# A change to a kernel

A Trainium2 kernel in raw Bass. Each change is traced through the code before it is run; then its result is given, and at the end why.

## The inputs

From the reference program:

~~~python
D_MODEL = 1024
BATCH = 1
SEQ = 256
DEPTH = 2
CHUNK = 64
Q_BLOCK = 128
EPS = 1e-6
POOL_WIDTH = D_MODEL // 4
POOL_WINDOWS = (2, 4, 8, 16)
POOL_GROUPS = len(POOL_WINDOWS)
POOL_GROUP_DIM = POOL_WIDTH // POOL_GROUPS
FOX_HEAD_DIM = 64
FOX_WIDTH = D_MODEL - POOL_WIDTH
FOX_HEADS = FOX_WIDTH // FOX_HEAD_DIM
SB_WIDTH = D_MODEL // 2
SB_HEAD_DIM = 64
SB_HEADS = SB_WIDTH // SB_HEAD_DIM
MLSTM_WIDTH = D_MODEL - SB_WIDTH
MLSTM_HEADS = 4
MLSTM_HEAD_DIM = MLSTM_WIDTH // MLSTM_HEADS
CONV_WIDTH = 4
D_FF = 7 * D_MODEL // 2
N_EXPERTS = 8
TOP_K = 2
EXPERT_ROWS = 128
EVEN_IN = POOL_WIDTH + 3 * FOX_WIDTH + FOX_HEADS
ODD_IN = 3 * SB_WIDTH + 4 * MLSTM_WIDTH + 2 * MLSTM_HEADS
kernel_name = 'hybrid_pool_fox_stickbreak_mlstm_moe_trunk'
F32 = jnp.float32
_drawn_inputs = setup_inputs
def setup_inputs(seed: int = 0) -> dict:
    key = jax.random.key(seed)
    ks = jax.random.split(key, 24)
    n_even = (DEPTH + 1) // 2
    n_odd = DEPTH // 2
    def dense(k, shape, fan_in):
        return jax.random.normal(k, shape, F32) * fan_in ** -0.5
    def gain(k, shape):
        return 1.0 + 0.1 * jax.random.normal(k, shape, F32)
    return {
        'x': jax.random.normal(ks[0], (BATCH, SEQ, D_MODEL), F32),
        'norm_mix_g': gain(ks[1], (DEPTH, D_MODEL)),
        'norm_ffn_g': gain(ks[2], (DEPTH, D_MODEL)),
        'norm_final_g': gain(ks[3], (D_MODEL,)),
        'ev_w_in': dense(ks[4], (n_even, D_MODEL, EVEN_IN), D_MODEL),
        'ev_b_forget': jax.random.uniform(ks[5], (n_even, FOX_HEADS), F32, 1.0, 6.0),
        'ev_pool_w': dense(ks[6], (n_even, POOL_GROUPS, POOL_GROUP_DIM, POOL_GROUP_DIM), POOL_GROUP_DIM),
        'ev_pool_scale': gain(ks[7], (n_even, POOL_WIDTH)),
        'ev_w_out': dense(ks[8], (n_even, D_MODEL, D_MODEL), D_MODEL),
        'ffn_w_gate': dense(ks[9], (n_even, D_MODEL, D_FF), D_MODEL),
        'ffn_w_up': dense(ks[10], (n_even, D_MODEL, D_FF), D_MODEL),
        'ffn_w_down': dense(ks[11], (n_even, D_FF, D_MODEL), D_FF),
        'od_w_in': dense(ks[12], (n_odd, D_MODEL, ODD_IN), D_MODEL),
        'od_b_igate': 0.1 * jax.random.normal(ks[13], (n_odd, MLSTM_HEADS), F32),
        'od_b_fgate': jax.random.uniform(ks[14], (n_odd, MLSTM_HEADS), F32, 3.0, 6.0),
        'od_conv_w': dense(ks[15], (n_odd, CONV_WIDTH, 2 * MLSTM_WIDTH), CONV_WIDTH),
        'od_head_norm_g': gain(ks[16], (n_odd, MLSTM_HEADS, MLSTM_HEAD_DIM)),
        'od_w_out': dense(ks[17], (n_odd, D_MODEL, D_MODEL), D_MODEL),
        'moe_w_router': dense(ks[18], (n_odd, D_MODEL, N_EXPERTS), D_MODEL),
        'moe_w_gate': dense(ks[19], (n_odd, N_EXPERTS, D_MODEL, D_FF), D_MODEL),
        'moe_w_up': dense(ks[20], (n_odd, N_EXPERTS, D_MODEL, D_FF), D_MODEL),
        'moe_w_down': dense(ks[21], (n_odd, N_EXPERTS, D_FF, D_MODEL), D_FF),
    }
def setup_inputs(seed=0):
    import zlib
    import numpy as np
    out = dict(_drawn_inputs(seed))
    spreads = {}
    factors = {'od_b_igate': 200.0}
    for name, (base, spread) in spreads.items():
        noise = np.random.default_rng([zlib.crc32(name.encode()), seed]).standard_normal(out[name].shape)
        drawn = base * np.exp(spread * noise) if base else spread * noise
        out[name] = __import__('jax').numpy.asarray(drawn.astype(out[name].dtype))
    for name, factor in factors.items():
        out[name] = (out[name] * factor).astype(out[name].dtype)
    return out
~~~

## The kernel

This version passes the check below. Parts that the changes do not touch are left out, as marked.

~~~python
from contextlib import ExitStack
import numpy as np
import concourse.bass as bass
from concourse import mybir
F32 = mybir.dt.float32
F32R = mybir.dt.float32r
I32 = mybir.dt.int32
ALU = mybir.AluOpType
ACT = mybir.ActivationFunctionType
AX = mybir.AxisListType.X
P = 128
SEQ = 256
T = SEQ // P
DM = 1024
DK = DM // P
# ... lines 16 to 18 left out
HD = 64
# ... lines 20 to 22 left out
TAPS = 4
# ... lines 24 to 26 left out
NE = 8
GRP = 32
NG = 3
SLOTS = NG * GRP
NQ = P // GRP
NOVER = (2 * SEQ) // (SLOTS + 1)
NITEM = NE + NOVER
# ... lines 34 to 43 left out
N_FFN = N_WO0 + WO_PIECES
# ... lines 45 to 48 left out
PARTS = ((0, 2048), (2048, 1536))
WIDTHS = tuple(width // NQ for _, width in PARTS)
# ... lines 51 to 103 left out
    def fill(self, name, bank, signals=1):
        self.count[bank] += 1
        self.signals[bank] += signals
        self.uses[name] = (bank, self.count[bank], self.signals[bank])
# ... lines 108 to 125 left out
FFN_ORDER = []
# ... lines 127 to 131 left out
def ends_a_fill(key):
    kind, c, h = key
# ... lines 134 to 136 left out
FFN_COUNTED = [k for k in FFN_ORDER if ends_a_fill(k) is None]
EXPERT_ORDER = [(kind, part, k) for part in range(len(PARTS)) for kind in "gu" for k in range(DK)]
# ... lines 139 to 141 left out
def piece_size(key):
    kind, part, _ = key
    return PIECE if kind == "d" else PARTS[part][1]
def ends_a_product(key):
    kind, part, k = key
# ... lines 147 to 149 left out
def ring_places():
    at, turn, places = 0, 0, []
    for key in EXPERT_ORDER:
        if at == RING:
            at, turn = 0, turn + 1
        assert at + piece_size(key) <= RING
        places.append((turn, at))
        at += piece_size(key)
# ... lines 158 to 164 left out
    before = (turn - 1) % TURNS
# ... lines 166 to 168 left out
DN = DM // NQ
# ... lines 170 to 173 left out
FIRST_ROWS = [rows for k in range(0, DK + 2, 2) for rows in ((0, k), (1, k - 2), (1, k - 1)) if 0 <= rows[1] < DK]
def plan_banks():
    banks = Banks()
# ... lines 177 to 243 left out
    for k in range(DK):
        banks.fill(("gather", 0, k), NG + k % NG)
    for k in range(DK):
        banks.fill(("gather", 1, k), 6 + k % 2)
    before = list(banks.count), list(banks.signals)
    for half in range(2):
        banks.fill(("sgt", half), 7)
    for part in range(len(PARTS)):
        for r in range(NG):
            banks.fill(("mg", part, r), r, NQ)
            banks.fill(("mu", part, r), NG + r, NQ)
    for r in range(NG):
        banks.fill(("md", r), DOWN_BANKS[r], NQ)
    for q in range(NQ):
        banks.fill(("mc", q), NG + q)
    per_item = [[a - b for a, b in zip(*pair)] for pair in zip((banks.count, banks.signals), before)]
    return banks.uses, *per_item
def build_trunk(nc, x_d, w, cst_d, out_d):
    uses, bank_fills_per_item, bank_signals_per_item = plan_banks()
    with ExitStack() as ctx:
        def sb(name, shape, dt=F32):
            return ctx.enter_context(nc.sbuf_tensor(name, shape, dt))
        def sem(name):
            return ctx.enter_context(nc.semaphore(name))
        bank = [ctx.enter_context(nc.psum_tensor(f"bank{b}", [P, 512], F32)) for b in range(8)]
# ... lines 269 to 276 left out
        expert_used = [sem(f"expert_used{q}") for q in range(NQ)]
        def ps(use):
            return bank[uses[use][0]][:, :]
        def filled(use, item=0):
            b, _, n = uses[use]
            return s_filled[b], n + item * bank_signals_per_item[b]
        def drained(use, item=0):
            b, n, _ = uses[use]
            return s_drained[b], n + item * bank_fills_per_item[b]
# ... lines 286 to 289 left out
        def open_bank(pe, use, item=0):
# ... lines 291 to 303 left out
        hn = sb("hn", [P, T, DM])
# ... lines 305 to 308 left out
        g_row = sb("g_row", [P, DM])
# ... lines 310 to 319 left out
        rstd = sb("rstd", [P, 5, T])
# ... lines 321 to 359 left out
        ml_h = hn[:, :, 0:512]
        ml_o = hn[:, :, 512:1024]
        xg_all, xg, m_act_t, sel, sel_q, sgt = layout(
            arena, (NE, DK, SLOTS), (DK, SLOTS), (NG, D_FF // P, GRP), (T, SLOTS), (T, NQ * SLOTS), (NG, SEQ))
        assert taken[0] <= ARENA and T * NE * SLOTS <= NG * D_FF // P * GRP
        m_silu, m_act, y_e = layout(expert_rows, (NG, 512), (NG, 512), (NG, DN))
# ... lines 366 to 371 left out
        (r_log, r_cmp, r_eq, r_rank, r_sel, r_max, r_e, r_sum, r_gate, r_pos, r_cnt, r_over, r_more, r_oc, r_pick,
         r_nth, r_prod, pos_i, gate_i, r_eidf) = layout(
            s_cols, (T, NE), (T * NE, NE), (T * NE, NE), (T, NE), (T, NE), (T, 1), (T, NE), (T, 1), (T, NE),
            (T, NE), (T, NE), (NE,), (NE,), (NE,), (NEXTRA, NE), (NEXTRA, NE), (NEXTRA * T, NE), (NITEM + 1, T),
            (NITEM + 1, T), (1 + NEXTRA,))
# ... lines 377 to 436 left out
        mh_inv = sem("mh_inv")
        mh_rstd = sem("mh_rstd")
        md_ready = sem("md_ready")
        r_in = sem("r_in")
        r_exp = sem("r_exp")
# ... lines 442 to 448 stand in the diff
            return (n + RAW_FIRST) % RAW
        def piece(buf, n, rows):
            return buf[:, raw_slot(n) if buf is raw else n % SPLITS, :].rearrange("p (k f) -> p k f", k=rows)
        def raw_landed(n):
            slot, turn = raw_slot(n), (n + RAW_FIRST) // RAW
            return raw_full[slot], 16 * (turn + (slot >= RAW_FIRST))
        def used(n):
# ... lines 456 to 464 left out
            key = FFN_ORDER[n - N_FFN]
            fill = ends_a_fill(key)
            if fill is not None:
                return filled(fill)
            return ffn_piece_used, FFN_COUNTED.index(key) + 1
        def split_done(n):
            return split_ready, n + 1
        def product(key):
            kind, part, _ = key
            return ("md", DOWN_ORDER[-1]) if kind == "d" else ("m" + kind, part, NG - 1)
        def expert_landed(j, item):
            return expert_full[j % FULLS], 16 * (j // FULLS + 1) + item * (16 * EXPERT_PIECES // FULLS)
        def wait_expert_used(eng, j, item):
            key = EXPERT_ORDER[j]
            if ends_a_product(key):
                eng.wait_ge(*filled(product(key), item))
            else:
                pieces = len(EXPERT_COUNTED) * item + EXPERT_COUNTED.index(key) + 1
                if not isinstance(item, int):
                    pieces = nc.sync.snap(pieces)
                for q in range(NQ):
# ... lines 486 to 495 left out
        class Steps:
            def __init__(self, eng, s):
                self.eng, self.s, self.n = eng, s, 0
            def mark(self, ins):
                self.n += 1
                ins.then_inc(self.s, 1)
# ... lines 502 to 504 left out
            def done(self, ins):
                self.wait(self.mark(ins))
        def job_target(job):
# ... lines 508 to 510 left out
            cols = slice(idx * SEQ, (idx + 1) * SEQ)
            if what == "a":
                return pool_a, 1.0, pairs
            if what == "v":
                return fv[:, :, cols], 1.0, pairs
            if what == "sv":
                return sv[:, :, cols], 1.0, pairs
            if what == "mo":
                return ml_o[:, :, cols], 1.0, pairs
# ... lines 520 to 527 left out
        def _(sp):
            def load(n, src):
                if n >= RAW:
                    sp.wait_ge(*split_done(n - RAW))
                sp.dma_start(piece(raw, n, src.shape[1]), src).then_inc(raw_full[raw_slot(n)], 16)
# ... lines 533 to 544 left out
            def expert_piece(wt, j):
                kind, part, k = EXPERT_ORDER[j]
                dst = ring[:, PLACES[j][1]:PLACES[j][1] + piece_size(EXPERT_ORDER[j])]
                if kind == "d":
                    first = PARTS[part][0] // P + 2 * k
                    return dst.rearrange("p (k f) -> p k f", k=2), columns(wt, 0, first, first + 2, DM)
                return dst.rearrange("p (k f) -> p k f", k=1), columns(wt, PARTS[part][0], k, k + 1, PARTS[part][1])
            def load_expert(wt, j):
                dst, src = expert_piece(wt[EXPERT_ORDER[j][0]], j)
                sp.dma_start(dst, src).then_inc(expert_full[j % FULLS], 16)
            def first_turn(expert, held_by):
                wt = {kind: expert_weights(kind, expert) for kind in "gu"}
                for j in range(FIRST_TURN):
                    wait_expert_used(sp, held_before(j), held_by)
                    load_expert(wt, j)
            def later_turns(item, expert):
                wt = {kind: expert_weights(kind, expert) for kind in "gud"}
                for j in range(FIRST_TURN, EXPERT_PIECES):
                    wait_expert_used(sp, held_before(j), item)
                    if EXPERT_ORDER[j] == ("d", 0, 0) and not isinstance(item, int):
                        sp.sem_inc(down_begun, 1)
                    load_expert(wt, j)
            for t in range(T):
                sp.dma_start(x[:, t, :], x_d[0, t * P:(t + 1) * P, :]).then_inc(x_loaded, 16)
            sp.dma_start(cst[:, :], cst_d[:, 0:C_BAND]).then_inc(cst_loaded, 16)
            for name, col, width, src_col in (("ev_w_in", S_F, FOX_H, EVEN_PIECES * SEQ),
                                              ("od_w_in", S_M, 2 * ML_H, ODD_PIECES * SEQ),
                                              ("moe_w_router", S_R, NE, 0)):
                sp.dma_start(w_small[:, :, col:col + width], columns(w[name][0], src_col, width=width)).then_inc(
# ... lines 574 to 584 left out
            for j in range(FIRST_TURN):
                if j < RAW:
                    sp.wait_ge(*split_done(N_MOE - RAW + j))
                elif j == RAW:
                    sp.wait_ge(*used(N_MOE - 1))
                load_expert(wt, j)
            for item in range(NE):
                later_turns(item, item)
                if item + 1 < NE:
                    first_turn(item + 1, item)
# ... lines 595 to 608 stand in the diff
            def transposes_of_norm(j):
                for t in range(T):
                    for i in range(4):
                        if t == 0:
                            open_bank(pe, ("norm", j, i))
                        if i % 2 == 0:
                            pe.wait_ge(hn_ready, 2 * T * j + 2 * t + i // 2 + 1)
                        for c in range(2):
                            last = nc.tensor.transpose(
                                ps(("norm", j, i))[:, (c * T + t) * P:(c * T + t + 1) * P],
                                hn[:, t, (2 * i + c) * P:(2 * i + c + 1) * P], ident)
# ... lines 620 to 625 left out
            def project(stage, n, jobs, base):
# ... lines 627 to 630 left out
                for c in range(2):
                    for k in range(DK):
                        out = ps(use)[:, c * SEQ:(c + 1) * SEQ]
                        half = slice(c * P, (c + 1) * P)
                        first, final = k == 0, k == DK - 1
                        if jobs[n][0] == "T":
                            last = mm3(out, wh[:, k, half], wl[:, k, half], ht_h[:, k, :], ht_l[:, k, :], first, final)
                        else:
                            last = mm3(out, ht_h[:, k, half], ht_l[:, k, half], wh[:, k, :], wl[:, k, :], first, final)
                last.then_inc(fill_sem(use), 1)
            def small_projection(use, col, width, j):
                rows = use + "_rows"
                open_bank(pe, rows)
                pe.wait_ge(ws_ready, 1)
                for k in range(DK):
                    if k % 2 == 0:
                        pe.wait_ge(*drained(("norm", j, k // 2)))
                    last = mm3(ps(rows)[0:width, 0:SEQ], ws_h[:, k, col:col + width], ws_l[:, k, col:col + width],
                               ht_h[:, k, :], ht_l[:, k, :], k == 0, k == DK - 1)
                last.then_inc(fill_sem(rows), 1)
# ... lines 651 to 663 left out
            def output_piece(layer, base, j, tiles=(0, 1)):
                pe.wait_ge(*split_done(base + j))
                wh, wl = piece(high, base + j, 2), piece(low, base + j, 2)
                for n in range(2 * tiles[0], 2 * tiles[-1] + 2):
                    t, cols = n // 2, slice(n % 2 * 512, n % 2 * 512 + 512)
# ... lines 669 to 671 left out
                    for k in range(2):
                        last = mm3(ps(use), mix_h[:, 2 * j + k, t * P:(t + 1) * P],
                                   mix_l[:, 2 * j + k, t * P:(t + 1) * P], wh[:, k, cols], wl[:, k, cols],
# ... lines 675 to 685 left out
            def pool_windows(g2):
                use = ("pool", g2)
                open_bank(pe, use)
                for g in range(2):
                    grp = 2 * g2 + g
                    o = ps(use)[g * HD:(g + 1) * HD, :]
                    cols = slice(grp * HD, (grp + 1) * HD)
                    mm(o[:, 0:P], pool_a[:, 0, cols], bands[:, 3 * grp, :], start=True, stop=True)
                    mm(o[:, P:2 * P], pool_a[:, 0, cols], bands[:, 3 * grp + 1, :], start=True, stop=False)
                    last = mm(o[:, P:2 * P], pool_a[:, 1, cols], bands[:, 3 * grp + 2, :], start=False, stop=True)
# ... lines 696 to 705 left out
            def fox(h):
                if h < FOX_H:
                    use = ("fox_s", h)
                    rows_h = slice((h % 2) * HD, (h % 2 + 1) * HD)
# ... lines 710 to 771 left out
            def ffn_gate_up(n, kind, c, h):
                g = 0 if kind == "g" else 1
                wh, wl = piece(high, n, DK), piece(low, n, DK)
                for j in (2 * h, 2 * h + 1):
# ... lines 776 to 778 left out
                    cols = slice((j % 2) * P, (j % 2 + 1) * P)
                    for k in range(DK):
                        if (g, c, j) == (0, 0, 0) and k % 2 == 0:
                            pe.wait_ge(*drained(("norm", 1, k // 2)))
                        last = mm3(ps(use)[:, g * SEQ:(g + 1) * SEQ], wh[:, k, cols], wl[:, k, cols], ht_h[:, k, :],
# ... lines 784 to 787 left out
            def ffn_down(n, c, h, quarters=range(4)):
                wh, wl = piece(high, n, 2), piece(low, n, 2)
                pe.wait_ge(fact_ready, 4 * c + 2 * h + 2)
                for q in quarters:
                    t, cols = q // 2, slice(q % 2 * 512, q % 2 * 512 + 512)
                    if c == 0 and h == 0:
                        open_bank(pe, ("fdown", q))
                    for k in range(2):
                        a = (c % 2) * 4 + 2 * h + k
                        last = mm3(ps(("fdown", q)), f_act_h[:, a, t * P:(t + 1) * P], f_act_l[:, a, t * P:(t + 1) * P],
                                   wh[:, k, cols], wl[:, k, cols], c == 0 and h == 0 and k == 0,
# ... lines 799 to 802 left out
            for j, key in enumerate(FFN_ORDER[:-2]):
                kind, c, h = key
                pe.wait_ge(*split_done(N_FFN + j))
                last = ffn_down(N_FFN + j, c, h) if kind == "d" else ffn_gate_up(N_FFN + j, kind, c, h)
                if key in FFN_COUNTED:
# ... lines 808 to 834 left out
            def stick_breaking(h):
                if h < SB_H:
                    use = ("sb_z", h)
                    rows_h = slice((h % 2) * HD, (h % 2 + 1) * HD)
# ... lines 839 to 925 left out
            mm(rk[:, 2 * NE:3 * NE], ones, r_sel[:, 0, :], start=True, stop=False)
            mm(rk[:, 2 * NE:3 * NE], ones, r_sel[:, 1, :], start=False, stop=True).then_inc(fill_sem("rank"), 1)
            def expert_gate_up(j, item):
                key = EXPERT_ORDER[j]
                kind, part, k = key
# ... lines 931 to 937 stand in the diff
                    if k == 0:
                        open_bank(pe, use, item)
                    for q in range(NQ):
                        ins = mm(ps(use)[q * GRP:(q + 1) * GRP, 0:width], rows[:, k, r * GRP:(r + 1) * GRP],
                                 weights[:, q, :, :], start=k == 0, stop=k == DK - 1)
                        if k == DK - 1:
                            ins.then_inc(fill_sem(use), 1)
                        elif r == NG - 1:
                            ins.then_inc(expert_used[q], 1)
            def expert_down(j, item):
                key = EXPERT_ORDER[j]
                _, part, m = key
                at = PLACES[j][1]
                first = PARTS[part][0] // P + 2 * m
                ends = ends_a_product(key)
                pe.wait_ge(*expert_landed(j, item))
                for r in DOWN_ORDER:
# ... lines 955 to 957 left out
                    for c in range(2):
                        for q in range(NQ):
                            ins = mm(ps(use)[q * GRP:(q + 1) * GRP, 0:DN], m_act_t[:, r, first + c, :],
                                     ring[:, at + c * DM + q * DN:at + c * DM + (q + 1) * DN],
                                     start=j == 4 * DK and c == 0, stop=ends and c == 1)
                            if ends and c:
                                ins.then_inc(fill_sem(use), 1)
                            elif c and r == DOWN_ORDER[-1]:
                                ins.then_inc(expert_used[q], 1)
# ... lines 967 to 974 left out
            def gather(half, k):
                use = ("gather", half, k)
                open_bank(pe, use)
                for t in range(T):
                    for part in (hn_h, hn_l):
                        last = mm(ps(use)[:, 0:GATHERED], part[:, t, k * P:(k + 1) * P],
                                  sel_all[:, t, half * GATHERED:(half + 1) * GATHERED],
                                  start=t == 0 and part is hn_h, stop=t == T - 1 and part is hn_l)
                last.then_inc(fill_sem(use), 1)
            def combine(item):
                for r in DOWN_ORDER:
                    pe.wait_ge(*drained(("md", r), item))
                for half in range(2):
                    pe.wait_ge(*drained(("sgt", half), item))
                for t in range(T):
                    for r in range(NG):
                        for q in range(NQ):
                            use = ("mc", q)
                            if t == 0 and r == 0:
                                open_bank(pe, use, item)
                            rows = slice(q * GRP, (q + 1) * GRP)
                            last = mm(ps(use)[:, t * DN:(t + 1) * DN], sgt[rows, r, t * P:(t + 1) * P], y_e[rows, r, :],
                                      start=r == 0, stop=r == NG - 1)
                            if t == T - 1 and r == NG - 1:
                                last.then_inc(fill_sem(use), 1)
            def expert_item(item, first=False):
                for j, key in enumerate(EXPERT_ORDER):
                    kind, part, k = key
                    if first and j < DK:
                        if k + 2 < DK:
                            gather(0, k + 2)
                        pe.wait_ge(*drained(("gather", 0, k)))
                    if kind == "d":
                        if key == ("d", 0, 0):
                            pe.wait_ge(turned_ready, 2 * NG * item + NG)
                        if key == ("d", 1, 0):
                            pe.wait_ge(turned_ready, 2 * NG * item + 2 * NG)
                        expert_down(j, item)
                    else:
# ... lines 1014 to 1020 stand in the diff
                        turned_selection(0, item)
                    if key == ("u", 0, 3):
                        turned_selection(1, item)
            def gather_extra(item):
                pe.wait_ge(over_sel_ready, item - NE + 1)
                pe.wait_ge(*drained(("md", 1), item - 1))
                for half in range(2):
                    if half:
                        pe.wait_ge(over_xg_ready, 2 * (item - NE) + half)
                    for k in range(4):
                        for t in range(T):
                            last = mm(bank[7][:, k * SLOTS:(k + 1) * SLOTS],
                                      hn[:, t, (half * 4 + k) * P:(half * 4 + k + 1) * P], sel[:, t, :],
                                      start=t == 0, stop=t == T - 1)
                    last.then_inc(over_gathered, 1)
                pe.wait_ge(over_xg_ready, 2 * (item - NE) + 2)
# ... lines 1037 to 1040 left out
            pe.wait_ge(all_sel_ready, 2 * T)
            expert_item(0, True)
            for k in range(DK):
                pe.wait_ge(*drained(("gather", 1, k)))
            for item in range(1, NE):
# ... lines 1046 to 1056 stand in the diff
            steps = Steps(act, act_step)
            def high_parts(first, count=1):
                for n in range(first, first + count):
                    make_high(act, n)
            def mix_high_part(chunk, use, scale=1.0):
                act.wait_ge(*filled(use))
                fn(mix_h[:, chunk, :], ps(use)[:, 0:SEQ], ACT.Copy, scale=scale).then_inc(mix_high, 1)
            def squares(j, added=None):
# ... lines 1065 to 1075 stand in the diff
                    act.wait_ge(inv_ready, T * j + t + 1)
                    fn(rstd[:, j, t:t + 1], inv_ms[:, j, t:t + 1], ACT.Sqrt, scale=float(DM)).then_inc(rstd_ready, 1)
            def norm_banks(j):
                for i in range(4):
                    act.wait_ge(*filled(("norm", j, i)))
# ... lines 1081 to 1199 left out
            fn(hn_h, hn[:, :, :], ACT.Copy).then_inc(hn_high, 1)
            act.wait_ge(r_in, 1)
            fn(r_e, r_e, ACT.Exp).then_inc(r_exp, 1)
            def gathered_rows(half, k):
                use = ("gather", half, k)
                act.wait_ge(*filled(use))
                fn(xg_all[:, half * FIRST_ITEMS:(half + 1) * FIRST_ITEMS, k, :],
                   ps(use)[:, 0:GATHERED].rearrange("p (i s) -> p i s", i=FIRST_ITEMS), ACT.Copy).then_inc(
                       drain_sem(use), 1)
            def gate_silu(part, item):
                for r in range(NG):
# ... lines 1211 to 1215 left out
            def expert_item(item, first=False):
                if first:
                    for half, k in FIRST_ROWS:
                        gathered_rows(half, k)
                gate_silu(0, item)
                for half in range(2):
                    use = ("sgt", half)
                    act.wait_ge(*filled(use, item))
                    rows = 2 - half
                    fn(sgt[:, 2 * half:2 * half + rows, :],
                       ps(use)[:, 0:rows * SEQ].rearrange("p (r c) -> p r c", r=rows), ACT.Copy).then_inc(
                           drain_sem(use), 1)
                gate_silu(1, item)
                for r in DOWN_ORDER:
                    use = ("md", r)
                    act.wait_ge(*filled(use, item))
                    fn(y_e[:, r, :], ps(use)[:, 0:DN], ACT.Copy).then_inc(drain_sem(use), 1)
            for item in range(NE):
# ... lines 1234 to 1244 stand in the diff
            def load_gain(j, src):
                if j:
                    pool.wait_ge(hn_ready, 2 * T * j)
                pool.dma_start(g_row[:, :], src.partition_broadcast(P)).then_inc(g_loaded, 16)
            load_gain(0, w["norm_mix_g"][0])
# ... lines 1250 to 1261 left out
            for g in range(4):
                half = slice((g % 2) * HD, (g % 2 + 1) * HD)
# ... lines 1264 to 1266 left out
            def mask_diagonals(v, mask, s):
                blocks = v.rearrange("p (b c) -> p b c", b=3)[:, 0:3:2, :]
                nc.gpsimd.tensor_tensor(blocks, blocks, mask[:, None, :].to_broadcast([P, 2, P]),
                                        ALU.mult).then_inc(s, 1)
# ... lines 1271 to 1284 left out
            load_gain(4, w["norm_final_g"])
            pool.wait_ge(hn_high, 1)
            nc.gpsimd.tensor_tensor(hn_l, hn[:, :, :], hn_h.bitcast(F32), ALU.subtract).then_inc(hn_split, 1)
        @block.vector
        def _(dve):
# ... lines 1290 to 1296 stand in the diff
                    dve.wait_ge(ssq_ready, SQUARES_BEFORE[j] + 2 * t + 2)
                    steps.done(V.tensor_scalar(inv_ms[:, j, t:t + 1], ssq[:, j, t, 0:1], ssq[:, j, t, 1:2], DM * EPS,
                                               ALU.add, ALU.add))
                V.reciprocal(inv_ms[:, j, t:t + 1], inv_ms[:, j, t:t + 1]).then_inc(inv_ready, 1)
                dve.wait_ge(rstd_ready, T * j + t + 1)
            def norm_rows(j, t):
                norm_factor(j, t)
                dve.wait_ge(g_loaded, 16 * (j + 1))
                for half in range(2):
                    cols = slice(half * 512, half * 512 + 512)
                    V.scalar_tensor_tensor(hn[:, t, cols], x[:, t, cols], rstd[:, j, t:t + 1], g_row[:, cols], ALU.mult,
                                           ALU.mult).then_inc(hn_ready, 1)
# ... lines 1309 to 1314 left out
            def copy_rows(use, width):
                rows = use + "_rows"
                dve.wait_ge(*filled(rows))
                V.tensor_copy(few_rows[0:width, :], ps(rows)[0:width, 0:SEQ]).then_inc(drain_sem(rows), 1)
            def low_parts(first, count=1):
                for n in range(first, first + count):
                    make_low(dve, n)
            def mix_low_part(chunk, use, number, scale=1.0):
                if number:
                    dve.wait_ge(mix_high, number)
                V.scalar_tensor_tensor(mix_l[:, chunk, :], ps(use)[:, 0:SEQ], scale, mix_h[:, chunk, :].bitcast(F32),
                                       ALU.mult, ALU.subtract).then_inc(drain_sem(use), 1)
            def drain_job(stage, jobs, n):
                dve.wait_ge(*filled((stage, n)))
                dst, scale, shape = job_target(jobs[n])
                V.tensor_scalar(dst, shape(ps((stage, n))), scale, None, ALU.mult).then_inc(
                    drain_sem((stage, n)), 1)
            def add_and_norm(j, added):
                for t in range(T):
                    for nh in range(2):
                        use = added + (2 * t + nh,)
                        quarter = x[:, t, nh * 512:(nh + 1) * 512]
                        dve.wait_ge(*filled(use))
                        V.tensor_tensor(quarter, quarter, ps(use), ALU.add).then_inc(drain_sem(use), 1)
# ... lines 1339 to 1354 left out
            V.tensor_tensor(fu, ps("fgate")[:, 0:T * FOX_H].rearrange("p (t h) -> p t h", t=T),
                            row_bias(b_fgate, FOX_H), ALU.add).then_inc(drain_sem("fgate"), 1)
            dve.wait_ge(*drained("fgate"))
            V.scalar_tensor_tensor(fe, fu, -1.0, fu, ALU.mult, ALU.min).then_inc(fu_ready, 1)
            dve.wait_ge(fln_ready, 1)
            steps.done(V.scalar_tensor_tensor(flf, fu, 0.0, fe, ALU.min, ALU.subtract))
            V.tensor_scalar(fnlf, flf, -1.0, None, ALU.mult).then_inc(flf_ready, 1)
# ... lines 1362 to 1364 left out
            def fox(h):
                if h < FOX_H:
# ... lines 1367 to 1369 left out
                    V.scalar_tensor_tensor(buf[:, 0:P], ps(use)[:, 0:P], fcum[:, 0, h:h + 1],
                                           cst[:, C_CM + P:C_CM + 2 * P], ALU.add, ALU.add)
                    V.scalar_tensor_tensor(buf[:, P:384], ps(use)[:, P:384], fcum[:, 1, h:h + 1],
                                           cst[:, C_CM:C_CM + 2 * P], ALU.add, ALU.add).then_inc(drain_sem(use), 1)
# ... lines 1374 to 1379 left out
                    V.tensor_scalar(buf[:, 0:P], buf[:, 0:P], finv[:, h, 0:1], None, ALU.mult)
                    V.tensor_scalar(buf[:, P:384], buf[:, P:384], finv[:, h, 1:2], None, ALU.mult).then_inc(
# ... lines 1382 to 1384 left out
            for n in range(FOX_AFTER + FOX_H + 2):
# ... lines 1386 to 1402 left out
                for g2 in range(2):
                    if h == POOL_STEP + g2 + 1:
                        dve.wait_ge(*filled(("poolmix", g2)))
                        scale = vec[:, V_POOL + g2:V_POOL + g2 + 1]
                        steps.done(V.tensor_scalar(mix_h[:, g2, :], ps(("poolmix", g2))[:, 0:SEQ], scale, None,
                                                   ALU.mult))
# ... lines 1409 to 1413 left out
            def gated_pair(c, h):
                for j in (2 * h, 2 * h + 1):
# ... lines 1416 to 1419 left out
                    V.tensor_tensor(f_v[:, j % 2, :], f_silu[:, j % 2, :], ps(use)[:, SEQ:2 * SEQ],
                                    ALU.mult).then_inc(drain_sem(use), 1)
# ... lines 1422 to 1440 left out
            V.tensor_tensor(mu, ps("mgate")[:, 0:T * 2 * ML_H].rearrange("p (t h) -> p t h", t=T),
                            row_bias(b_mgate, 2 * ML_H), ALU.add).then_inc(drain_sem("mgate"), 1)
            dve.wait_ge(*drained("mgate"))
            V.scalar_tensor_tensor(me, mu[:, :, ML_H:], -1.0, mu[:, :, ML_H:], ALU.mult, ALU.min).then_inc(mu_ready, 1)
# ... lines 1445 to 1452 left out
            def gate_rows(h):
# ... lines 1454 to 1461 left out
                V.scalar_tensor_tensor(ml_r[:, h, :], ml_r[:, h, :], -1.0, ml_f[:, 0, :], ALU.mult,
                                       ALU.min).then_inc(mr_ready, 1)
                dve.wait_ge(mr_ready, h + 1)
            def conv_chunk(k):
# ... lines 1466 to 1469 left out
                n = steps.mark(V.tensor_scalar(dst, src, tap(TAPS - 1), None, ALU.mult))
                for d in range(1, TAPS):
                    steps.wait(n)
                    ins = V.scalar_tensor_tensor(dst[:, d:], src[:, 0:SEQ - d], tap(TAPS - 1 - d), dst[:, d:],
# ... lines 1474 to 1476 left out
                    else:
                        ins.then_inc(conv_ready, 1)
            def stick_breaking(h):
                if h < SB_H:
# ... lines 1481 to 1483 left out
                    V.scalar_tensor_tensor(sb_sp[:, h % 3, :], z, 0.0, sb_l[:, h % 2, :], ALU.max,
                                           ALU.add).then_inc(sbsp_ready, 1)
# ... lines 1486 to 1514 left out
            def ml_exponent(h):
                V.tensor_scalar(ml_e[:, h % 3, 0:SEQ], ml_r[:, h, :], m_an[:, 0, h:h + 1], 0.0, ALU.add, ALU.min)
                V.tensor_scalar(ml_e[:, h % 3, SEQ:384], ml_r[:, h, P:SEQ], m_an[:, 1, h:h + 1], 0.0, ALU.add,
                                ALU.min).then_inc(me_in, 1)
            ml_exponent(0)
            for h in range(ML_H + 1):
                if h < ML_H:
# ... lines 1522 to 1526 left out
                    V.scalar_tensor_tensor(ml_w[:, h % 4, :], ml_e[:, h % 3, :], P ** -0.5, ps(use)[:, 0:384],
                                           ALU.mult, ALU.mult).then_inc(drain_sem(use), 1)
                if h:
# ... lines 1530 to 1534 left out
                    steps.done(V.scalar_tensor_tensor(m_den[:, g, :], m_den[:, g, :], -1.0, m_den[:, g, :],
                                                      ALU.mult, ALU.max))
                    steps.done(V.tensor_tensor(m_den[:, g, :], m_den[:, g, :], m_em[:, :, g], ALU.max))
                    steps.done(V.reciprocal(m_rden[:, g, :], m_den[:, g, :]))
                    for t in range(T):
                        last = V.tensor_scalar(ml_h[:, t, g * P:(g + 1) * P], o[:, t, 0:P], m_rden[:, g, t:t + 1],
                                               None, ALU.mult)
                    last.then_inc(drain_sem(use), 1)
            dve.wait_ge(mh_sq, T * ML_H)
            steps.done(V.tensor_scalar(m_inv, m_ssq, 1.0 / P, EPS, ALU.mult, ALU.add))
# ... lines 1545 to 1548 left out
            for t in range(T):
                heads = ml_h[:, t, :].rearrange("p (h d) -> p h d", h=ML_H)
                steps.done(V.tensor_tensor(heads, heads, m_rstd[:, :, t:t + 1].to_broadcast([P, ML_H, P]),
                                           ALU.mult))
                V.tensor_tensor(ml_h[:, t, :], ml_h[:, t, :], ml_o[:, t, :], ALU.mult).then_inc(md_ready, 1)
# ... lines 1554 to 1556 left out
            def one_hot(item):
                for t in range(T):
                    pos = pos_i[:, bass.ds(item, 1), t]
                    slot = cst[:, C_IOTA:C_IOTA + SLOTS].rearrange("p (r s) -> p r s", r=NG)
                    last = V.tensor_scalar(sel_q[:, t, :].rearrange("p (r q s) -> p r q s", r=NG, q=NQ),
                                           slot[:, :, None, :].to_broadcast([P, NG, NQ, GRP]), pos,
                                           gate_i[:, bass.ds(item, 1), t], ALU.is_equal, ALU.mult)
# ... lines 1564 to 1569 left out
            def one_hot_first(half):
                items = slice(half * FIRST_ITEMS, (half + 1) * FIRST_ITEMS)
# ... lines 1572 to 1583 left out
            steps.done(V.tensor_reduce(r_max, r_log, AX, ALU.max))
            V.tensor_tensor(r_e, r_log, r_max.to_broadcast([P, T, NE]), ALU.subtract).then_inc(r_in, 1)
            for t in range(T):
# ... lines 1587 to 1591 left out
                steps.done(V.tensor_tensor(eq_t, eq_t, cst[:, C_TIE:C_TIE + NE * NE].rearrange(
                    "p (a b) -> p a b", a=NE), ALU.mult))
                steps.done(V.tensor_tensor(cmp_t, cmp_t, eq_t, ALU.add))
                steps.done(V.tensor_reduce(r_rank[:, t, :], cmp_t, AX, ALU.add))
# ... lines 1596 to 1598 left out
            steps.done(V.tensor_tensor(r_e, r_e, r_sel, ALU.mult))
            steps.done(V.tensor_reduce(r_sum, r_e, AX, ALU.add))
            steps.done(V.reciprocal(r_sum, r_sum))
            steps.done(V.tensor_tensor(r_gate, r_e, r_sum.to_broadcast([P, T, NE]), ALU.mult))
            dve.wait_ge(*filled("rank"))
            V.tensor_copy(r_cnt[:, 0, :], ps("rank")[:, 2 * NE:3 * NE])
            V.tensor_tensor(r_pos, ps("rank")[:, 0:T * NE].rearrange("p (t e) -> p t e", t=T), r_sel,
                            ALU.mult).then_inc(drain_sem("rank"), 1)
            dve.wait_ge(*drained("rank"))
            steps.done(V.tensor_scalar(r_pos, r_pos, -1.0, None, ALU.add))
# ... lines 1609 to 1613 left out
            for k in range(1, DK, 2):
                use = ("gather", 0, k)
                dve.wait_ge(*filled(use))
                V.tensor_copy(xg_all[:, 0:FIRST_ITEMS, k, :],
# ... lines 1618 to 1622 left out
            steps.done(V.tensor_tensor(r_over, r_over, r_more, ALU.add))
            steps.done(V.tensor_tensor_scan(r_oc, ones[:, 0:NE], r_over, 0.0, ALU.mult, ALU.add))
            steps.done(V.tensor_scalar(r_eidf[:, 0:1], r_oc[:, NE - 1:NE], float(NE), None, ALU.add))
# ... lines 1626 to 1629 left out
            steps.done(V.scalar_tensor_tensor(r_pick, r_nth, 0.0, r_pick, ALU.is_ge, ALU.mult))
            steps.done(V.tensor_scalar(r_nth, r_nth, float(SLOTS), float(SLOTS), ALU.mult, ALU.add))
            prod = r_prod.rearrange("p (j t) e -> p j t e", t=T)
            for table, values_of in ((pos_i, r_pos), (gate_i, r_gate)):
                for t in range(T):
                    value = values_of[:, t, None, :].to_broadcast([P, NEXTRA, NE])
                    if table is pos_i:
                        steps.done(V.tensor_tensor(prod[:, :, t, :], value, r_nth, ALU.subtract))
                        value = prod[:, :, t, :]
                    last = V.tensor_tensor(prod[:, :, t, :], r_pick, value, ALU.mult)
                steps.done(last)
                steps.done(V.tensor_reduce(table[:, NE:NE + NEXTRA, :], prod, AX, ALU.add))
            steps.done(V.tensor_tensor(r_pick, r_pick, cst[:, None, C_EID:C_EID + NE].to_broadcast([P, NEXTRA, NE]),
                                       ALU.mult))
            steps.done(V.tensor_reduce(r_eidf[:, 1:1 + NEXTRA], r_pick, AX, ALU.add))
            V.tensor_copy(route_i[0:1, 0:1 + NEXTRA], r_eidf[0:1, 0:1 + NEXTRA]).then_inc(route_ready, 1)
            def gated(part, item):
                width, first = WIDTHS[part], PARTS[part][0] // P
                blocks = width // GRP
                for r in range(NG):
# ... lines 1650 to 1652 left out
                    if part:
                        dve.wait_ge(turned_ready, 2 * NG * item + r + 1)
                    V.tensor_tensor(m_act[:, r, 0:width], m_silu[:, r, 0:width], ps(use)[:, 0:width],
                                    ALU.mult).then_inc(drain_sem(use), 1)
                for r in range(NG):
                    dve.wait_ge(*drained(("mu", part, r), item))
                    V.transpose(m_act_t[:, r, first:first + blocks, :].rearrange("p b c -> p (b c)"),
                                m_act[:, r, 0:width]).then_inc(turned_ready, 1)
            def add_contributions(item):
                for q in range(NQ):
                    use = ("mc", q)
                    cols = x[:, :, q * DN:(q + 1) * DN]
                    dve.wait_ge(*filled(use, item))
                    V.tensor_tensor(cols, cols, ps(use).rearrange("p (t c) -> p t c", t=T), ALU.add).then_inc(
                        drain_sem(use), 1)
            def expert_item(item, first=False):
                if not first:
                    add_contributions(item - 1)
                    for half in range(2):
                        dve.wait_ge(*filled(("sgt", half), item - 1))
                one_hot(item)
                gated(0, item)
                gated(1, item)
            def rows_extra(item):
                one_hot_extra(item)
                for half in range(2):
                    dve.wait_ge(over_gathered, 2 * (item - NE) + half + 1)
                    V.tensor_copy(xg[:, 4 * half:4 * half + 4, :],
                                  bank[7][:, 0:4 * SLOTS].rearrange("p (k s) -> p k s", k=4)).then_inc(over_xg_ready, 1)
# ... lines 1682 to 1698 stand in the diff
def kernel(**inputs):
    import concourse.bacc as _bacc
    from concourse.bass_utils import run_bass_kernel_spmd as _run
    nc = _bacc.Bacc("TRN2", target_bir_lowering=False, num_devices=1)
    arrays, aps = {}, {}
# ... lines 1704 to 1709 left out
    out_d = nc.dram_tensor("out_trunk", (1, SEQ, DM), F32, kind="ExternalOutput").ap()
    build_trunk(nc, aps["x"], aps, cst_d, out_d)
    r = _run(nc, [arrays], core_ids=[0])
    return r.results[0]["out_trunk"]
~~~

## The check

Each version is built for the chip and then run in the instruction-level simulator with its race detector on. The run must end, and the outputs must be finite and agree with the reference within bounds. A version can fail by a data race, a semaphore race, a deadlock, NaN or inf, wrong values, a read of memory that it has not written, or a refusal by the build. The simulator fills memory that was never written with NaN and refuses most reads of bytes that still belong to an earlier tile. The race detector takes semaphore waits and drains, with what follows from them, as order. Queue order serves between TensorE's matmuls and transposes, except in the row-tile case below; on another engine it does not order a compute instruction's write after an earlier compute instruction's read, whatever the distance. It also counts as data races, when nothing orders them, two engines on one PSUM bank and 32-partition quadrant, reads included; two matmuls from different row tiles of one tiling mode into one bank and quadrant; and two Pool instructions in which different Q7 cores both read or both write the same 16 partitions, the cores being counted from each operand's start partition. A wait on an engine's compute instruction covers its earlier compute instructions. Most reads of SBUF or PSUM bytes last written under another tensor's name are refused, padding included.

## Change 1, to the kernel above

~~~diff
--- before.py
+++ after.py
@@ -442,7 +442,7 @@
         rsel_ready = sem("rsel_ready")
         route_ready = sem("route_ready")
         sel_ready = sem("sel_ready")
-        experts_done = sem("experts_done")
+        x_final = sem("x_final")
         out_ready = sem("out_ready")
         out_done = sem("out_done")
         def raw_slot(n):
@@ -595,14 +595,19 @@
             sp.wait_ge(route_ready, 1)
             n_items = sp.value_load(route_i[0:1, 0:1], min_val=NE, max_val=NITEM)
             extra = [sp.value_load(route_i[0:1, 1 + j:2 + j], min_val=0, max_val=NE - 1) for j in range(NOVER)]
-            for over in range(NOVER):
-                with sp.If(n_items > NE + over):
-                    first_turn(extra[over], NE + over - 1)
-                    later_turns(NE + over, extra[over])
+            def extra_items(over):
+                if over < NOVER:
+                    with sp.If(n_items > NE + over):
+                        first_turn(extra[over], NE + over - 1)
+                        later_turns(NE + over, extra[over])
+                        extra_items(over + 1)
+            extra_items(0)
             for t in range(T):
-                sp.wait_ge(out_ready, t + 1)
-                sp.dma_start(out_d[0, t * P:(t + 1) * P, :], hn[:, t, :]).then_inc(out_done, 16)
-            sp.wait_ge(out_done, 16 * T)
+                for half in range(2):
+                    cols = slice(half * 512, half * 512 + 512)
+                    sp.wait_ge(out_ready, 2 * t + half + 1)
+                    sp.dma_start(out_d[0, t * P:(t + 1) * P, cols], hn[:, t, cols]).then_inc(out_done, 16)
+            sp.wait_ge(out_done, 16 * 2 * T)
         @block.tensor
         def _(pe):
             mm = nc.tensor.matmul
@@ -931,7 +936,7 @@
                 width = WIDTHS[part]
                 at = PLACES[j][1]
                 weights = ring[:, at:at + NQ * width].rearrange("p (b q i) -> p q b i", q=NQ, i=GRP)
-                rows = xg_all[:, item, :, :] if isinstance(item, int) else xg
+                rows = xg_all[:, item, :, :] if item < NE else xg
                 pe.wait_ge(*expert_landed(j, item))
                 for r in range(NG):
                     use = ("m" + kind, part, r)
@@ -1014,7 +1019,7 @@
                         expert_gate_up(j, item)
                     if first and j < DK:
                         gather(1, j)
-                    if key == ("g", 0, 1) and not first:
+                    if key == ("g", 0, 1) and 0 < item < NE:
                         combine(item - 1)
                     if key == ("u", 0, 0):
                         pe.wait_ge(sel_ready, item + 1)
@@ -1046,11 +1051,15 @@
                 expert_item(item)
             pe.wait_ge(route_ready, 1)
             n_items = pe.value_load(route_i[0:1, 0:1], min_val=NE, max_val=NITEM)
-            with pe.Fori(NE, NITEM) as item:
-                with pe.If(n_items > item):
-                    gather_extra(item)
-                    expert_item(item)
-            combine(n_items - 1)
+            combine(NE - 1)
+            def extra_items(item):
+                if item < NITEM:
+                    with pe.If(n_items > item):
+                        gather_extra(item)
+                        expert_item(item)
+                        combine(item)
+                        extra_items(item + 1)
+            extra_items(NE)
         @block.scalar
         def _(act):
             fn = nc.scalar.activation
@@ -1065,11 +1074,14 @@
                 if added is not None:
                     fn(unread[:, :], inv_ms[:, j - 1, :], ACT.Sqrt)
                 for t in range(T):
-                    if added is None:
+                    if j == 0:
                         fn(hn[:, t, :], x[:, t, :], ACT.Square, accum_out=ssq[:, j, t, 0:1]).then_inc(ssq_ready, 1)
                     else:
                         for half in range(2):
-                            act.wait_ge(*drained(added + (2 * t + half,)))
+                            if added is None:
+                                act.wait_ge(x_final, 2 * t + half + 1)
+                            else:
+                                act.wait_ge(*drained(added + (2 * t + half,)))
                             cols = slice(half * 512, half * 512 + 512)
                             fn(hn[:, t, cols], x[:, t, cols], ACT.Square,
                                accum_out=ssq[:, j, t, half:half + 1]).then_inc(ssq_ready, 1)
@@ -1234,11 +1246,13 @@
                 expert_item(item, item == 0)
             act.wait_ge(route_ready, 1)
             n_items = act.value_load(route_i[0:1, 0:1], min_val=NE, max_val=NITEM)
-            with act.Fori(NE, NITEM) as item:
-                with act.If(n_items > item):
-                    expert_item(item)
+            def extra_items(item):
+                if item < NITEM:
+                    with act.If(n_items > item):
+                        expert_item(item)
+                        extra_items(item + 1)
+            extra_items(NE)
             fn(unread[:, :], inv_ms[:, 3, :], ACT.Sqrt)
-            act.wait_ge(experts_done, 1)
             squares(4)
         @block.gpsimd
         def _(pool):
@@ -1290,7 +1304,7 @@
             V = nc.vector
             steps = Steps(dve, dve_step)
             def norm_factor(j, t):
-                if j in (0, 4):
+                if j == 0:
                     dve.wait_ge(ssq_ready, SQUARES_BEFORE[j] + t + 1)
                     steps.done(V.tensor_scalar(inv_ms[:, j, t:t + 1], ssq[:, j, t, 0:1], DM * EPS, None, ALU.add))
                 else:
@@ -1682,17 +1696,33 @@
             for item in range(NE):
                 expert_item(item, item == 0)
             n_items = dve.value_load(route_i[0:1, 0:1], min_val=NE, max_val=NITEM)
-            with dve.Fori(NE, NITEM) as item:
-                with dve.If(n_items > item):
-                    rows_extra(item)
-                    expert_item(item)
-            add_contributions(n_items - 1)
-            V.memset(r_max, 0.0).then_inc(experts_done, 1)
+            def extra_items(item):
+                if item < NITEM:
+                    with dve.If(n_items > item):
+                        rows_extra(item)
+                        expert_item(item)
+                        extra_items(item + 1)
+            def last_contributions(t):
+                for q in range(NQ):
+                    use = ("mc", q)
+                    if t == 0:
+                        dve.wait_ge(*filled(use, n_items - 1))
+                    cols = x[:, t, q * DN:(q + 1) * DN]
+                    ins = V.tensor_tensor(cols, cols, ps(use)[:, t * DN:(t + 1) * DN], ALU.add)
+                    if q % 2:
+                        ins.then_inc(x_final, 1)
+            def final_rows(t):
+                norm_factor(4, t)
+                for half in range(2):
+                    cols = slice(half * 512, half * 512 + 512)
+                    V.scalar_tensor_tensor(hn[:, t, cols], x[:, t, cols], rstd[:, 4, t:t + 1], g_row[:, cols],
+                                           ALU.mult, ALU.mult).then_inc(out_ready, 1)
+            extra_items(NE)
             dve.wait_ge(g_loaded, 16 * 5)
             for t in range(T):
-                norm_factor(4, t)
-                V.scalar_tensor_tensor(hn[:, t, :], x[:, t, :], rstd[:, 4, t:t + 1], g_row[:, :], ALU.mult,
-                                       ALU.mult).then_inc(out_ready, 1)
+                last_contributions(t)
+            for t in range(T):
+                final_rows(t)
 _WEIGHTS = ["norm_mix_g", "norm_ffn_g", "norm_final_g", "ev_w_in", "ev_b_forget", "ev_pool_w", "ev_pool_scale",
             "ev_w_out", "ffn_w_gate", "ffn_w_up", "ffn_w_down", "od_w_in", "od_b_igate", "od_b_fgate", "od_conv_w",
             "od_head_norm_g", "od_w_out", "moe_w_router", "moe_w_gate", "moe_w_up", "moe_w_down"]
~~~

### Trace

1. The hunks, in order.
 - Semaphores: `experts_done` is replaced by `x_final`.
 - SP: the extra items become nested `If`s, and the output leaves in four half-row DMAs from `hn`, with `out_ready` 1..4 and `out_done` 64.
 - PE `expert_gate_up`: `rows` is chosen by `item < NE`.
 - PE `expert_item`: the inner `combine(item - 1)` runs only for `0 < item < NE`.
 - PE tail: `combine(NE - 1)`, then nested `If`s over Python ints, each with its own `combine(item)`.
 - ACT `squares`: j = 4 is split into halves that wait on `x_final`.
 - ACT tail: nested `If`s, and the `experts_done` wait is gone.
 - DVE `norm_factor`: j = 4 takes the two-column branch.
 - DVE tail: nested `If`s, `last_contributions` (x, banks 3..6), `final_rows` (hn), and the memset is removed.

2. Trip counts. NOVER = 512 // 97 = 5 and NITEM = 13, so items 8..12 nest five deep. The test at depth `item` is `n_items > item`. With n_items = 8 no body runs; with 10, the bodies for 8 and 9 run and the test for 10 fails; with 13, all five run. The same items run as under the old loop, and all engines load the same `route_i` word after `route_ready`, or on DVE after producing it. SP keeps `first_turn(extra[over], NE + over - 1)` in the same order.

3. Are int items mistaken for resident experts? `xg_all` has NE = 8 entries. Items 1..7 take `xg_all[:, item]`, and item 8 takes `xg` through `item < NE`. The other printed `isinstance` tests lie in SP-side helpers, which already received ints. `one_hot` takes `bass.ds(item, 1)` for items 0..7 as ints, and `pos_i` has NITEM + 1 = 14 rows, so row 12 is in bounds. The bodies of `open_bank`, `turned_selection` and `one_hot_extra` are partly left out and are not judged.

4. Combine coverage. The old code combined item-1 at key ("g",0,1). Now items 1..7 combine 0..6, the tail combines 7, and each extra body combines its own item. With n_items = 10, the combines are 0..6, 7, 8, 9: each once. DVE calls `add_contributions(item - 1)` in items 1..9, which consumes 0..8, and `last_contributions` consumes 9. None is missing or doubled. With n_items = 8, DVE consumes 0..6 and then 7.

5. Does the earlier combine break the bank order? The plan puts `mc` in banks 3..6 after `mu` and `md` of the same item. `combine(7)` follows item 7's down products and comes before `mu` of item 8, which matches the counts. `mg` of item 8 uses banks 0..2, so its movement relative to `mc` changes no `mc` count. Fill numbers such as `n + item * bank_signals_per_item[b]` keep their meaning.

6. Could PE and DVE wait on each other? PE `combine(7)` needs ACT's drains of `md` and `sgt` for item 7, and earlier drains of banks 3..6, which come from item 7's gated products and downs. None requires DVE to have begun item 8. DVE `rows_extra(8)` then waits `over_gathered` 1 and 2, which PE issues after `combine(7)`. PE waits `over_xg_ready`, which DVE issues there. DVE next runs `add_contributions(7)`, already filled, and drains `mc`, which lets `mu` of item 8 open. At item 9 the same chain holds with `combine(8)` already issued. At the end, `combine(12)` needs only ACT drains and item 12's products. The cycle does not form.

7. Operands of combine. It reads `sgt` and `y_e`. ACT rewrites `sgt` for item 8 only after `filled(("sgt", half), 8)`, fed by `turned_selection(…, 8)`, which follows `combine(7)` on PE. `y_e` is rewritten after `md` of item 8. Bank 7 in `gather_extra(8)`: ACT's reads of `sgt` and of `md` 1 for item 7 were waited on inside `combine(7)`. The reuse is covered.

8. `last_contributions` counts. `x_final` is incremented at q = 1 and q = 3. For t = 0: q 0 and 1 finish columns 0..511, value 1; q 2 and 3 finish 512..1023, value 2. For t = 1: values 3 and 4. ACT waits `2 * t + half + 1` = 1, 2, 3, 4. A wait on an engine's compute instruction covers its earlier compute instructions, so the un-incremented q = 0 write is covered. The shapes are [P,256] against `ps(use)[:, t*256:(t+1)*256]`, inside 512 columns. All four fills are waited on at t = 0, and the t = 1 columns belong to the same signalled fill. The missing `drain_sem` is not needed: no later fill opens those banks.

9. Is x safe across the last two additions? The Trainium skill's Vector page warns that the DRAIN does not secure a same-engine read-after-write. Between the addition of item 8 and of item 9, PE opens the banks on DVE's drains and signals `filled(("mc", q), 9)`, so the wait carries the order. In `final_rows(0)`, x is read after `rstd_ready`, which ACT raises after having waited on `x_final` 1 and 2.

10. ACT's `squares(4)`. The line after the hunk, `act.wait_ge(inv_ready, T * j + t + 1)`, sits at the depth of the t loop. So ACT does two squares for t = 0, then waits for `inv_ready` 9. DVE runs both `last_contributions` first, which wait on nothing from ACT's squares, then `norm_factor(4, 0)` waits `SQUARES_BEFORE[4] + 2`. Earlier squares number 2 + 3*4 = 14, and that total excludes j = 4, so 16 is ACT's second new increment and 18 the last. Old increments per t were one, and the branch matches the new two. `ssq` columns 0 and 1 at j = 4 are both written by `accum_out`; its declaration is left out, but the same two columns are used for j = 1..3.

11. Is `hn` overwritten while still read? `gather_extra` reads `hn` on PE. ACT's first square writes `hn[:, 0, 0:512]` after `x_final` 1, which follows DVE's wait on the last `mc` fill. The skill's TensorE page states that matmuls complete in program order, so every gather is over. Pool's read of `hn` for `hn_l` precedes the gathers through `hn_split`, whose PE wait is not printed, but `hn_l` is a gather operand and that path is unchanged. ACT reads x half 0 while DVE adds to other quarters: disjoint.

12. Output. `final_rows` writes each half of `hn[:, t]` after `rstd_ready`, hence after ACT's squares of that t. ACT's t = 1 squares touch `hn[:, 1]`, while DVE and the DMA handle `hn[:, 0]`. `out_ready` reaches 1..4 and SP waits 1..4. Four DMAs add 64, and the only `out_done` wait is for 64, so no partial count is trusted. `g_row` is covered by `g_loaded` 80.

13. The riskiest new access is ACT's early squares over `hn` and x while DVE is still adding. It is closed by `act.wait_ge(x_final, 2 * t + half + 1)` with the increments at q = 1 and 3. Residual risk lies in left-out helper bodies seeing int items at 8 and above. The forecast is that the version passes.

Verdict before the run: it passes the check (chance of passing: 86 in 100).

### Result

The version passed the check. It also gave the right result on a Trainium2 chip.

## Why change 1 passed

A near version failed with a data race:

~~~text
PsumBankConflict: PSUM bank conflict (core 0): DVE READ(bank3) and the earlier PE WRITE(bank3) both use PSUM bank 3, partitions 0-31, and nothing orders them: the earlier instruction is PE instruction #9481 and engine DVE is only synchronized with PE instructions through #9469.
Prior Instruction I-14078 :  PE Matmult out=[dt.float32@bank3_set+256:[[512, 128], [1, 256]]] in=[dt.float32@expert_rows_53_set+3584:[[4096, 32], [1, 256]], dt.float32@arena_set+11200:[[12288, 32], [1, 128]]] start_tensor_calc=False stop_tensor_calc=True tile_size=(32, 128) tile_position=(0, 0)  update:S[filled3]++1
[cut]
~~~

From that version to this one:

~~~diff
--- before.py
+++ after.py
@@ -256,5 +256,5 @@
         banks.fill(("md", r), DOWN_BANKS[r], NQ)
     for q in range(NQ):
-        banks.fill(("mc", q), NG + q, T)
+        banks.fill(("mc", q), NG + q)
     per_item = [[a - b for a, b in zip(*pair)] for pair in zip((banks.count, banks.signals), before)]
     return banks.uses, *per_item
@@ -1001,5 +1001,5 @@
                             last = mm(ps(use)[:, t * DN:(t + 1) * DN], sgt[rows, r, t * P:(t + 1) * P], y_e[rows, r, :],
                                       start=r == 0, stop=r == NG - 1)
-                            if r == NG - 1:
+                            if t == T - 1 and r == NG - 1:
                                 last.then_inc(fill_sem(use), 1)
             def expert_item(item, first=False):
@@ -1706,6 +1706,6 @@
                 for q in range(NQ):
                     use = ("mc", q)
-                    signal, n = filled(use, n_items - 1)
-                    dve.wait_ge(signal, n - (T - 1 - t))
+                    if t == 0:
+                        dve.wait_ge(*filled(use, n_items - 1))
                     cols = x[:, t, q * DN:(q + 1) * DN]
                     ins = V.tensor_tensor(cols, cols, ps(use)[:, t * DN:(t + 1) * DN], ALU.add)
~~~

The place closest to breaking is `last_contributions`, which reads each `mc` bank in two passes. At t = 0 DVE reads columns 0..255 of bank 3 for q = 0. PE also writes columns 256..511 of that bank, for t = 1. Those bytes are disjoint, but the bank and quadrants are the same.

Two lines keep it right. `combine` signals only under `if t == T - 1 and r == NG - 1:`. DVE runs `dve.wait_ge(*filled(use, n_items - 1))` before its first read. The last matmul into each bank is therefore done before DVE touches it.

The near version signalled once per t, with `banks.fill(("mc", q), NG + q, T)`. DVE waited for `n - (T - 1 - t)`, so at t = 0 it waited for one signal fewer. The message names the rest: PE writes `bank3_set+256` with `stop_tensor_calc=True` at `tile_position=(0, 0)`, which is t = 1, r = 2, q = 0. DVE was synchronized through #9469 and the write is #9481. The gap of 12 is NG * NQ, one t pass.

The deciding rule stands in the message and the check: two engines on one PSUM bank and quadrant need an order. The Trainium skill's PSUM page agrees, counting disjoint columns as a collision too.

The trace in hindsight. The forecast was right. Step 8 decided it: all four fills are waited on at t = 0, and the t = 1 columns belong to the same signalled fill. It gave this as byte coverage and never put it as a bank conflict or quoted the signalling line in `combine`; step 13 ranked ACT's squares as riskier instead.

Recounts hold: 14 earlier squares, thresholds 16 and 18, `inv_ready` 9, `out_done` 64, `g_loaded` 80.

Steps 3, 5, 9 and 10 rested partly on left-out lines: the helper bodies, `DOWN_BANKS`, `open_bank`, and the `SQUARES_BEFORE` and `ssq` definitions. The pass settles these doubts for the tested input, in the simulator. The number of extra items that ran is not printed.

To carry over. When a drain of a PSUM bank is split into column passes, check that the producer's signal and the first pass's wait cover every matmul into that bank, including those for columns read later.
